# A change to a kernel

A Trainium2 kernel in Tile. Each change is traced through the code before it is run; then its result is given, and at the end why.

## The inputs

From the reference program:

~~~python
D_MODEL = 1024
BATCH = 1
SEQ = 1024
DEPTH = 1
DEC_BATCH = 1
DEC_SEQ = 64
PAST_LEN = 1024
CHUNK = 64
N_HEADS = 16
HEAD_DIM = 64
D_ATT = N_HEADS * HEAD_DIM
D_CONV = D_MODEL
CONV_W = 31
N_PAST_CHUNKS = 8
ATT_PAST = N_PAST_CHUNKS * CHUNK
REL_CLIP = 128
D_FF = 2816
FFN_W = 3
PLE_DIM = 256
N_IN = 2 * D_CONV + 3 * D_ATT + 2 * D_MODEL
SPLITS = [D_CONV, 2 * D_CONV, 2 * D_CONV + D_ATT, 2 * D_CONV + 2 * D_ATT, 2 * D_CONV + 3 * D_ATT]
EPS = 1e-6
NEG_INF = -1e30
kernel_name = "streaming_conformer_hybrid_step"
_first_inputs = setup_inputs
_narrow_inputs = setup_inputs
~~~

The reference program's inputs, by name, type and shape:

~~~text
x_prompt: float32 [1, 1024, 1024]
x_sample: float32 [1, 64, 1024]
p_prompt: float32 [1, 1, 1024, 256]
p_sample: float32 [1, 1, 64, 256]
cache_att_k: float32 [1, 1, 512, 16, 64]
cache_att_v: float32 [1, 1, 512, 16, 64]
state_conv: float32 [1, 1, 30, 1024]
state_ffn_conv: float32 [1, 1, 2, 2816]
norm_mix: float32 [1, 1024]
w_in: float32 [1, 1024, 7168]
conv_dw: float32 [1, 31, 1024]
conv_dw_b: float32 [1, 1024]
conv_ln_g: float32 [1, 1024]
conv_ln_b: float32 [1, 1024]
w_conv_out: float32 [1, 1024, 1024]
rel_table: float32 [1, 16, 257]
w_att_out: float32 [1, 1024, 1024]
b_gate: float32 [1, 2048]
w_out: float32 [1, 1024, 1024]
norm_ffn: float32 [1, 1024]
w_ffn_up: float32 [1, 1024, 5632]
ffn_dw: float32 [1, 3, 2816]
ffn_dw_b: float32 [1, 2816]
w_ffn_down: float32 [1, 2816, 1024]
norm_ple: float32 [1, 1024]
w_ple_gate: float32 [1, 1024, 1024]
w_ple_proj: float32 [1, 256, 1024]
norm_final: float32 [1024]
~~~

## The kernel

This version passes the check below. Parts that the changes do not touch are left out, as marked.

~~~python
from contextlib import ExitStack
import numpy as np
import concourse.bass as bass
import concourse.tile as tile
from concourse import mybir
from concourse._compat import with_exitstack
F32 = mybir.dt.float32
F32R = mybir.dt.float32r
AF = mybir.ActivationFunctionType
ALU = mybir.AluOpType
PSUM = bass.MemoryType.PSUM
DRAM = bass.MemoryType.DRAM
P = 128
D = 1024
KT = 8
SEQ = 1024
SMP = 64
T = SEQ + SMP
DFF = 2816
NF = DFF // P
NH = 16
PAST = 512
CW = 31
EPS = 1e-6
BIG = 1e30
GR = [(0, 384), (384, 384), (768, 320)]
CW_S = 2 * (CW - 1) + SEQ
UW = 1152
CCOL = SEQ + (CW - 1) + SMP
CGR = [(0, 384), (384, 384), (768, CCOL - 768)]
UPW = 2 + SEQ + 2 + SMP
PAIR = 2184
KW = SEQ + PAST + SMP
PCOLS = {}
_o = 0
for _n, _c in (("norm_mix", 8), ("conv_dw", 8 * CW), ("conv_dw_b", 8), ("conv_ln_g", 8), ("conv_ln_b", 8),
               ("b_gate", 16), ("norm_ffn", 8), ("ffn_dw", NF * 3), ("ffn_dw_b", NF), ("norm_ple", 8),
               ("norm_final", 8), ("state_conv", 8 * (CW - 1)), ("state_ffn", NF * 2)):
    PCOLS[_n] = _o
    _o += _c
NPAR = _o
@with_exitstack
def encoder_step(ctx: ExitStack, tc: tile.TileContext, I, O):
    nc = tc.nc
    dma_in = nc.sync.dma_start
    dma_st = nc.gpsimd.dma_start
    dma_act = nc.scalar.dma_start
    const = ctx.enter_context(tc.tile_pool(name="const", bufs=1))
    dram = ctx.enter_context(tc.tile_pool(name="dram", bufs=1, space=DRAM))
    wp = ctx.enter_context(tc.tile_pool(name="wp", bufs=2))
    xc = ctx.enter_context(tc.tile_pool(name="xc", bufs=8))
    ap_ = ctx.enter_context(tc.tile_pool(name="pa", bufs=8))
    ident = const.tile([P, P], F32, name="ident")
    cc = const.tile([P, NPAR + 4 * NF + 10], F32, name="cc")
# ... lines 55 to 57 left out
    ones, mhalf, sv, rv = cc[:, o:o + 1], cc[:, o + 1:o + 4], cc[:, o + 4:o + 7], cc[:, o + 7:o + 10]
    e_d = dram.tile([NH, 767], F32, name="e_d")
    f_d = [dram.tile([P, 767], F32, name="f_d") for _ in range(NH)]
    a_d = dram.tile([KT, P, 2, T], F32, name="a_d")
    s_d = dram.tile([16, P, T], F32, name="s_d")
    def pc(name, i):
        o = PCOLS[name] + i
        return par[:, o:o + 1]
# ... lines 66 to 70 left out
    def w_load():
        i = ws["loaded"]
        if i >= len(units):
            return
        src, k, _ = units[i]
        t = wp.tile([P, KT, P], F32, tag="raw", name="raw", bufs=2)
        dma_in(out=t[:, 0:k, :], in_=src)
        raws[i] = t
        ws["loaded"] += 1
    def w_split():
# ... lines 81 to 86 left out
        raw = raws.pop(i)
        if big:
            pool, tag = (ap_, "pair") if big == "a" else (bp_[0], "pb")
            hl = pool.tile([P, 2, KT, P], F32R, tag=tag, name="wbig")
        else:
            hl = wp.tile([P, 2, KT, P], F32R, tag="whl", name="whl", bufs=2)
# ... lines 93 to 97 left out
    def w_use():
        i = ws["used"]
        while ws["split"] <= i:
            w_split()
        ws["used"] += 1
        return hls.pop(i)
    def w_ahead(n=1):
        while ws["split"] < min(ws["used"] + n, len(units)):
            w_split()
        while ws["loaded"] < min(ws["split"] + 2, len(units)):
            w_load()
    def mm3(ps, hl, rhs, c0, n, K=KT, hook=None, wsel=None):
        wsel = wsel or (lambda hl, s, k: hl[:, s, k, :])
        for k in range(K):
            r = rhs[k]
            nc.tensor.matmul(ps, lhsT=wsel(hl, 0, k), rhs=r[:, 0, c0:c0 + n], start=(k == 0), stop=False)
            nc.tensor.matmul(ps, lhsT=wsel(hl, 0, k), rhs=r[:, 1, c0:c0 + n], start=False, stop=False)
            nc.tensor.matmul(ps, lhsT=wsel(hl, 1, k), rhs=r[:, 0, c0:c0 + n], start=False, stop=(k == K - 1))
            if hook is not None and k == K // 2 - 1:
                hook()
    def split_into(dst, c0, n, src, scale=1.0):
        nc.scalar.activation(out=dst[:, 0, c0:c0 + n], in_=src, func=AF.Copy, scale=scale)
        nc.vector.scalar_tensor_tensor(out=dst[:, 1, c0:c0 + n], in0=src, scalar=scale,
                                       in1=dst[:, 0, c0:c0 + n].bitcast(F32), op0=ALU.mult, op1=ALU.subtract)
    misc = [None]
    def norm_parts(srcs, gain, R, n, dst, c0, tmp):
        hn = {}
        for f in range(KT + 1):
            if f < KT:
                hn[f] = tmp()
                nc.vector.scalar_tensor_tensor(out=hn[f][:, 0:n], in0=srcs[f], scalar=pc(gain, f), in1=R[:, 0:n],
                                               op0=ALU.mult, op1=ALU.mult)
                nc.scalar.activation(out=dst[f][:, 0, c0:c0 + n], in_=hn[f][:, 0:n], func=AF.Copy)
            if f >= 1:
                nc.gpsimd.tensor_tensor(out=dst[f - 1][:, 1, c0:c0 + n], in0=hn[f - 1][:, 0:n],
                                        in1=dst[f - 1][:, 0, c0:c0 + n].bitcast(F32), op=ALU.subtract)
    def col_mean(acc_ap, n, name, add_eps, power):
        nt = (n + P - 1) // P
        ps = misc[0].tile([P, 512], F32, tag="m", name="st_ps")
        for t in range(nt):
            nc.tensor.matmul(ps[:, t:t + 1], lhsT=acc_ap[:, t * P:(t + 1) * P], rhs=ones, start=True, stop=True)
        nc.vector.tensor_scalar(out=sv[:, 0:nt], in0=ps[:, 0:nt], scalar1=EPS if add_eps else 0.0, scalar2=None,
                                op0=ALU.add)
        if power:
            nc.gpsimd.tensor_tensor(out=rv[:, 0:nt], in0=sv[:, 0:nt], in1=mhalf[:, 0:nt], op=ALU.pow)
            return rv
        return sv
    def spread(col, n):
        nt = (n + P - 1) // P
        ps = misc[0].tile([P, 512], F32, tag="m", name="sp_ps")
        for t in range(nt):
            nc.tensor.matmul(ps[:, t * P:(t + 1) * P], lhsT=col[:, t:t + 1].to_broadcast([P, P]), rhs=ident,
                             start=True, stop=True)
        return ps
    with tc.manual_schedule():
        order_1a = [("gb", 0), ("ga", 0), ("q", 0), ("k", 0), ("v", 0)]
        fill = [
            [("gb", 1), ("ga", 1), ("gb", 2), ("ga", 2)],
            [("gb", 3), ("ga", 3), ("s", 0), ("s", 1)],
            [("gb", 4), ("ga", 4), ("gb", 5), ("ga", 5)],
            [("gb", 6), ("ga", 6), ("s", 2), ("s", 3)],
            [("gb", 7), ("ga", 7), ("s", 4), ("s", 5)],
            [("s", 6), ("s", 7), ("s", 8)],
            [("s", 9), ("s", 10), ("s", 11)],
            [("s", 12), ("s", 13), ("s", 14)],
        ]
# ... lines 164 to 167 left out
        order_1a.append(("s", 15))
        base = {"ga": 0, "gb": 8, "q": 16, "k": 24, "v": 32, "s": 40}
        for kind, i in order_1a:
            units.append((w_in[base[kind] + i], KT, False))
        for f in range(8):
            units.append((I["w_conv_out"][f], KT, False))
        for f in range(8):
            units.append((I["w_att_out"][f], KT, False))
        for f in range(8):
            units.append((I["w_out"][f], KT, "a" if f >= 2 else False))
        chunks = [[0, 1, 2, 3, 4], [5, 6, 7, 8, 9], [10, 11, 12, 13, 14], [15, 16, 17, 18, 19], [20, 21]]
        for ci, ch in enumerate(chunks):
            for i in ch:
                units.append((w_up[i], KT, False))
                units.append((w_up[NF + i], KT, False))
                if ci > 0 and i == (ch[-1] if ci == len(chunks) - 1 else ch[0]):
# ... lines 184 to 190 left out
        hT = [ap_.tile([P, 2, T], F32R, tag="pair", name="hT") for _ in range(KT)]
        xt = [xc.tile([P, CCOL], F32, tag="xc", name="xt") for _ in range(KT)]
        for g, (c0, n) in enumerate(GR):
# ... lines 194 to 203 left out
        at = att.enter_context(tc.tile_pool(name="att", bufs=1))
        pjp = att.enter_context(tc.tile_pool(name="pj", bufs=2, space=PSUM))
        ps_s = att.enter_context(tc.tile_pool(name="ps_s", bufs=1, space=PSUM))
        ps_t = att.enter_context(tc.tile_pool(name="ps_t", bufs=1, space=PSUM))
        ps_o = att.enter_context(tc.tile_pool(name="ps_o", bufs=1, space=PSUM))
        ps_m = att.enter_context(tc.tile_pool(name="ps_m", bufs=1, space=PSUM))
        misc[0] = ps_m
        hd = {}
        def head_sum(g):
            c0, n = GR[g]
            acc = at.tile([P, 384], F32, tag="sg", name="acc", bufs=2)
# ... lines 215 to 217 left out
            for f in range(KT):
                if f == 0:
                    nc.scalar.activation(out=acc[:, 0:n], in_=xt[f][:, c0:c0 + n], func=AF.Square)
                else:
                    sq = at.tile([P, 640], F32, tag="s", name="sq", bufs=3)
                    nc.scalar.activation(out=sq[:, 0:n], in_=xt[f][:, c0:c0 + n], func=AF.Square)
                    nc.vector.tensor_tensor(out=acc[:, 0:n], in0=acc[:, 0:n], in1=sq[:, 0:n], op=ALU.add)
        def head_mean(g):
            hd[g] = col_mean(hd[g], GR[g][1], "mix", True, True)
        def head_parts(g):
            c0, n = GR[g]
            R = spread(hd[g], n)
            norm_parts([xt[f][:, c0:c0 + n] for f in range(KT)], "norm_mix", R, n, hT, c0,
                       lambda: at.tile([P, 640], F32, tag="s", name="hn", bufs=3))
        def head_small():
            rr = at.tile([NH, 257], F32, tag="kst", name="rr")
            dma_in(out=rr, in_=I["rel_rev"])
            et = at.tile([NH, 767], F32, tag="vst", name="et")
            nc.vector.tensor_scalar(out=et[:, 511:767], in0=rr[:, 0:256], scalar1=-1.0, scalar2=None, op0=ALU.mult)
            nc.vector.tensor_scalar(out=et[:, 0:511], in0=rr[:, 0:1].to_broadcast([NH, 511]), scalar1=-1.0,
                                    scalar2=None, op0=ALU.mult)
            dma_st(out=e_d, in_=et)
            for hh in range(NH):
                dma_st(out=f_d[hh], in_=e_d[hh:hh + 1, :].to_broadcast([P, 767]))
        bg = []
        debt = [0.0]
        def bg_tick(budget, most):
            debt[0] = min(debt[0] + budget, 2.5)
            while bg and debt[0] > 0 and most > 0:
                cost, fn = bg.pop(0)
                fn()
                debt[0] -= cost
                most -= 1
        c_t = {}
        u_t = {}
        def conv_jobs(f):
            st = {}
            def tap0():
                c_t[f] = xc.tile([P, CCOL], F32, tag="xc", name="c")
                u = u_t[f]
                nc.vector.tensor_scalar(out=c_t[f], in0=u[:, 0:CCOL], scalar1=pc("conv_dw", f * CW),
                                        scalar2=pc("conv_dw_b", f), op0=ALU.mult, op1=ALU.add)
            def tap(j):
                def go():
                    nc.vector.scalar_tensor_tensor(out=c_t[f], in0=u_t[f][:, j:j + CCOL],
                                                   scalar=pc("conv_dw", f * CW + j), in1=c_t[f],
                                                   op0=ALU.mult, op1=ALU.add)
                    if j == CW - 1:
                        u_t.pop(f)
                return go
            bg.append((0.7, tap0))
            for j in range(1, CW):
                bg.append((1.24, tap(j)))
            if f == KT - 1:
                ln_jobs()
        def ln_jobs():
            for gi, (c0, n) in enumerate(CGR):
                st = {}
                def a_add(f, c0=c0, n=n, st=st):
                    def go():
                        if f == 1:
                            st["acc"] = xc.tile([P, UW], F32, tag="u", name="lacc", bufs=2)
                            if n < 384:
                                nc.vector.memset(st["acc"][:, n:384], 0.0)
                            a = c_t[0][:, c0:c0 + n]
                        else:
                            a = st["acc"][:, 0:n]
                        nc.vector.tensor_tensor(out=st["acc"][:, 0:n], in0=a, in1=c_t[f][:, c0:c0 + n], op=ALU.add)
                    return go
                def a_mean(n=n, st=st):
                    st["mv"] = col_mean(st["acc"], n, "ln", False, False)
                def a_spread(key, n=n, st=st):
                    def go():
                        ps = spread(st[key], n)
                        st["B"] = at.tile([P, 384], F32, tag="lnb", name="lnb")
                        nc.scalar.activation(out=st["B"][:, 0:n], in_=ps[:, 0:n], func=AF.Copy)
                    return go
                def a_center(f, c0=c0, n=n, st=st):
                    def go():
                        c = c_t[f][:, c0:c0 + n]
                        nc.vector.tensor_tensor(out=c, in0=c, in1=st["B"][:, 0:n], op=ALU.subtract)
                    return go
                def a_sq(f, c0=c0, n=n, st=st):
                    def go():
                        c = c_t[f][:, c0:c0 + n]
                        if f == 0:
                            nc.scalar.activation(out=st["acc"][:, 0:n], in_=c, func=AF.Square)
                            st["sq"] = xc.tile([P, UW], F32, tag="u", name="lsq", bufs=2)
                        else:
                            o = 384 * (f % 2)
                            nc.scalar.activation(out=st["sq"][:, o:o + n], in_=c, func=AF.Square)
                            nc.vector.tensor_tensor(out=st["acc"][:, 0:n], in0=st["acc"][:, 0:n],
                                                    in1=st["sq"][:, o:o + n], op=ALU.add)
                    return go
                def a_rstd(n=n, st=st):
                    st["rv"] = col_mean(st["acc"], n, "ln", True, True)
                def a_norm(f, c0=c0, n=n, st=st):
                    def go():
                        c = c_t[f][:, c0:c0 + n]
                        nc.vector.tensor_tensor(out=c, in0=c, in1=st["B"][:, 0:n], op=ALU.mult)
                        nc.scalar.activation(out=c, in_=c, func=AF.Identity, scale=pc("conv_ln_g", f),
                                             bias=pc("conv_ln_b", f))
                        o = 384 * (f % 2)
                        nc.scalar.activation(out=st["sq"][:, o:o + n], in_=c, func=AF.Tanh)
                    return go
                def a_silu(f, c0=c0, n=n, st=st):
                    def go():
                        c = c_t[f][:, c0:c0 + n]
                        o = 384 * (f % 2)
                        nc.vector.scalar_tensor_tensor(out=c, in0=st["sq"][:, o:o + n], scalar=1.0, in1=c,
                                                       op0=ALU.add, op1=ALU.mult)
                    return go
                for f in range(1, KT):
                    bg.append((0.5, a_add(f)))
                bg.append((2.6, lambda: None))
                bg.append((2.6, a_mean))
                bg.append((2.6, a_spread("mv")))
                for f in range(KT + 1):
                    if f < KT:
                        bg.append((0.5, a_center(f)))
                    if f >= 1:
                        bg.append((0.6, a_sq(f - 1)))
                bg.append((2.6, lambda: None))
                bg.append((2.6, a_rstd))
                bg.append((2.6, a_spread("rv")))
                for f in range(KT):
                    bg.append((0.5, a_norm(f)))
                    if f >= 1:
                        bg.append((0.5, a_silu(f - 1)))
                bg.append((0.5, a_silu(KT - 1)))
        cur = {}
        pipe = []
        stages = {"s": [], "t": [], "pv": [], "at": []}
        def head_tiles(i):
            return cur[i]
        def step_S(st):
            i, p, h = st["i"], st["p"], st["h"]
            c = cur[i]
            smp = p == 8
            m = SMP if smp else P
            q0 = P * p
            if smp:
                n, k0, b0 = PAST + SMP, SEQ, 0
            else:
                k0 = max(0, P * p - PAST)
                n = P * p + P - k0
                b0 = 640 - n
            st.update(m=m, n=n, vb=(8 if smp else k0 // P), q0=q0)
            nh, w = (2, n // 2) if n > 512 else (1, n)
            ps = ps_s.tile([P, 2, 512], F32, tag="s", name="s_ps")
            hb = 64 * h
            for x in range(nh):
                a = k0 + x * w
                nc.tensor.matmul(ps[0:m, x, 0:w], lhsT=c["Q"][h][:, q0:q0 + m], rhs=c["K"][h][:, a:a + w],
                                 start=True, stop=False)
                nc.tensor.matmul(ps[0:m, x, 0:w], lhsT=c["QL"][hb:hb + 64, q0:q0 + m],
                                 rhs=c["K"][h][hb:hb + 64, a:a + w], start=False, stop=True)
            s = at.tile([P, 640], F32, tag="s", name="s", bufs=3)
            sm = at.tile([P, 2], F32, tag="sm", name="sm", bufs=4)
            nc.vector.tensor_tensor_reduce(
                out=s[0:m, 0:n].rearrange("p (x c) -> p x c", x=nh), in0=ps[0:m, 0:nh, 0:w],
                in1=c["bias"][h][0:m, b0:b0 + n].rearrange("p (x c) -> p x c", x=nh),
                scale=1.0, scalar=3e38, op0=ALU.add, op1=ALU.min, accum_out=sm[0:m, 0:1])
            nc.scalar.activation(out=s[0:m, 0:n], in_=s[0:m, 0:n], func=AF.Exp, scale=-1.0, bias=sm[0:m, 0:1],
                                 accum_out=sm[0:m, 1:2])
            st.update(s=s, sm=sm)
        def step_T(st):
            m, n, s = st["m"], st["n"], st["s"]
            nb = (n + P - 1) // P
            ps = ps_t.tile([P, 1024], F32, tag="t", name="t_ps")
            for b in range(nb):
                w = min(P, n - b * P)
                nc.tensor.transpose(ps[0:w, b * P:b * P + m], s[0:m, b * P:b * P + w], ident[0:m, 0:m])
            pt = at.tile([P, 640], F32, tag="pt", name="pt", bufs=2)
            if m == P:
                nc.scalar.activation(out=pt[:, 0:n], in_=ps[:, 0:n], func=AF.Copy)
            else:
                nc.scalar.activation(out=pt[:, 0:512].rearrange("p (b q) -> p b q", q=P)[:, :, 0:m],
                                     in_=ps[:, 0:512].rearrange("p (b q) -> p b q", q=P)[:, :, 0:m], func=AF.Copy)
                nc.scalar.activation(out=pt[0:64, 512:512 + m], in_=ps[0:64, 512:512 + m], func=AF.Copy)
            st.update(pt=pt, nb=nb)
        def step_PV(st):
            m, n, pt, h = st["m"], st["n"], st["pt"], st["h"]
            c = cur[st["i"]]
            o_ps = ps_o.tile([P, 512], F32, tag="o", name="o_ps")
            for b in range(st["nb"]):
                w = min(P, n - b * P)
                nc.tensor.matmul(o_ps[0:m, 0:64], lhsT=pt[0:w, b * P:b * P + m],
                                 rhs=c["v"][0:w, st["vb"] + b, h * 64:h * 64 + 64], start=(b == 0),
                                 stop=(b == st["nb"] - 1))
            rs = at.tile([P, 1], F32, tag="rs", name="rs", bufs=2)
            nc.vector.reciprocal(out=rs[0:m], in_=st["sm"][0:m, 1:2])
            if h == 0:
                c["o"] = at.tile([P, P], F32, tag="o", name="o", bufs=2)
            st["o"] = c["o"]
            nc.vector.tensor_scalar(out=c["o"][0:m, h * 64:h * 64 + 64], in0=o_ps[0:m, 0:64], scalar1=rs[0:m],
                                    scalar2=None, op0=ALU.mult)
        def step_AT(st):
            m = st["m"]
            ps = ps_m.tile([P, 512], F32, tag="m", name="at_ps")
            nc.tensor.transpose(ps[:, 0:m], st["o"][0:m, :], ident[0:m, 0:m])
            aT = at.tile([P, 2, P], F32R, tag="aT", name="aT", bufs=2)
            split_into(aT, 0, m, ps[:, 0:m])
            dma_st(out=a_d[st["i"]][:, :, st["q0"]:st["q0"] + m], in_=aT[:, :, 0:m].bitcast(F32))
        pe_bg = []
        def tick(budget=1.3):
            ready_at = list(stages["at"])
            if stages["pv"]:
                st = stages["pv"].pop(0)
                step_PV(st)
                if st["h"] == 1:
                    stages["at"].append(st)
            bg_tick(budget, 1)
            if stages["t"]:
                st = stages["t"].pop(0)
                step_T(st)
                stages["pv"].append(st)
            if pipe:
                st = pipe.pop(0)
                step_S(st)
                stages["t"].append(st)
            if ready_at:
                step_AT(stages["at"].pop(0))
            elif pe_bg:
                if pe_bg[0][0] <= 0:
                    pe_bg.pop(0)[1]()
                elif pe_bg:
                    pe_bg[0][0] -= 1
            bg_tick(0.0, 9)
        def load_head(i):
            c = cur[i]
            c["bias"] = []
            for h in range(2):
                b = at.tile([P, 640], F32, tag=f"bias{h}", name="bias")
                f0 = f_d[2 * i + h][0, 0:1]
                dma_in(out=b, in_=bass.AP(tensor=f0.tensor, offset=f0.offset + 127, ap=[[766, P], [1, 640]]))
                nc.gpsimd.memset(b[0:64, 576:640], BIG)
                nc.gpsimd.memset(b[64:128, 0:64], BIG)
                c["bias"].append(b)
        def kc_load(i):
            kc_t[i] = at.tile([P, 576], F32, tag="kst", name="kc")
            dma_in(out=kc_t[i][:, 0:PAST], in_=I["k_cache"][i])
        def kv_cache(i):
            c = cur[i]
            kc = kc_t.pop(i)
            for h in range(2):
                a = 64 * h
                nc.scalar.activation(out=c["K"][h][a:a + 64, SEQ:SEQ + PAST], in_=kc[a:a + 64, 0:PAST], func=AF.Copy)
            for h in range(2):
                a, b = (0, 64) if h == 0 else (64, 0)
                kt = c["K"][h]
                nc.vector.tensor_tensor(out=kt[b:b + 64, SEQ:SEQ + PAST], in0=kc[a:a + 64, 0:PAST],
                                        in1=kt[a:a + 64, SEQ:SEQ + PAST].bitcast(F32), op=ALU.subtract)
        kc_t = {}
        def segs(c0, n, base, sbase):
            out = []
            if c0 < SEQ:
                w = min(n, SEQ - c0)
                out.append((0, w, base + c0))
            if c0 + n > SEQ:
                w = c0 + n - SEQ
                out.append((n - w, w, sbase))
            return out
        def job_begin(kind, i):
            hl = w_use()
            if kind == "q":
                cur[i] = {"Q": [at.tile([P, T], F32R, tag=f"Q{h}", name="Q") for h in range(2)],
                          "QL": at.tile([P, T], F32R, tag="QL", name="QL")}
                load_head(i)
                kc_load(i)
            if kind == "k":
                cur[i]["K"] = [at.tile([P, KW], F32R, tag=f"K{h}", name="K") for h in range(2)]
                kv_cache(i)
            return hl
        def job(kind, i):
            hl = job_begin(kind, i)
            for g in range(3):
                job_group(kind, i, g, hl)
                if g == 0:
                    w_ahead(1)
        def job_group(kind, i, g, hl):
                c0, n = GR[g]
                ps_full = pjp.tile([P, 512], F32, tag="pj", name="pj")
                ps = ps_full[:, 0:n]
                mm3(ps, hl, hT, c0, n, hook=tick)
                if kind == "gb":
                    if g == 0:
                        u = xc.tile([P, UW], F32, tag="u", name="u", bufs=2)
                        u_t[i] = u
                        nc.gpsimd.memset(u[:, 0:CW - 1], 0.0)
                        o = PCOLS["state_conv"] + i * (CW - 1)
                        nc.gpsimd.tensor_copy(u[:, CW - 1 + SEQ:2 * (CW - 1) + SEQ], par[:, o:o + CW - 1])
                    for a, w, d in segs(c0, n, CW - 1, 2 * (CW - 1) + SEQ):
                        nc.scalar.activation(out=u_t[i][:, d:d + w], in_=ps[:, a:a + w], func=AF.Tanh, scale=0.5)
                elif kind == "ga":
                    u = u_t[i]
                    for a, w, d in segs(c0, n, CW - 1, 2 * (CW - 1) + SEQ):
                        nc.vector.scalar_tensor_tensor(out=u[:, d:d + w], in0=u[:, d:d + w], scalar=1.0,
                                                       in1=ps[:, a:a + w], op0=ALU.add, op1=ALU.mult)
                    if g == 2:
                        cst = at.tile([P, 2 * (CW - 1)], F32, tag="cst", name="cst")
                        nc.scalar.activation(out=cst[:, 0:30], in_=u[:, SEQ:SEQ + 30], func=AF.Copy, scale=0.5)
                        nc.scalar.activation(out=cst[:, 30:60], in_=u[:, CW_S + 64 - 30:CW_S + 64], func=AF.Copy,
                                             scale=0.5)
                        dma_act(out=O["conv_new"][:, i, :], in_=cst)
                        conv_jobs(i)
                elif kind == "s":
                    sg = at.tile([P, 384], F32, tag="sg", name="sg", bufs=2)
                    nc.scalar.activation(out=sg[:, 0:n], in_=ps, func=AF.Tanh, scale=0.5, bias=pc("b_gate", i))
                    dma_act(out=s_d[i][:, c0:c0 + n], in_=sg[:, 0:n])
                elif kind == "q":
# ... lines 529 to 541 left out
                elif kind == "k":
# ... lines 543 to 554 left out
                    if g == 1:
                        c["kst"] = at.tile([P, 576], F32, tag="kst", name="kst")
# ... lines 557 to 560 left out
                elif kind == "v":
                    c = cur[i]
                    if g == 0:
                        c["v"] = at.tile([P, 13, P], F32, tag="v", name="v")
                        c["vst"] = at.tile([P, T], F32, tag="vst", name="vst")
                        dma_in(out=c["v"][:, 8:12, :], in_=I["v_cache"][i])
                    nc.scalar.activation(out=c["vst"][:, c0:c0 + n], in_=ps, func=AF.Copy)
                    def vt(c=c, c0=c0, n=n, g=g):
                        tp = ps_m.tile([P, 512], F32, tag="m", name="v_ps")
# ... lines 570 to 591 left out
        for nm, w, fac in (("conv_dw", 8 * CW, 0.5), ("conv_ln_g", 8, 0.5), ("conv_ln_b", 8, 0.5),
                           ("b_gate", 16, 0.5), ("state_conv", 8 * (CW - 1), 2.0)):
            o = PCOLS[nm]
            nc.vector.tensor_scalar(out=par[:, o:o + w], in0=par[:, o:o + w], scalar1=fac, scalar2=None, op0=ALU.mult)
        head_sum(1)
        hb_, ha_ = job_begin("gb", 0), job_begin("ga", 0)
        job_group("gb", 0, 0, hb_)
        head_mean(1)
        head_parts(1)
        head_sum(2)
        job_group("ga", 0, 0, ha_)
        head_mean(2)
        job_group("gb", 0, 1, hb_)
        head_parts(2)
        job_group("ga", 0, 1, ha_)
        job_group("gb", 0, 2, hb_)
        job_group("ga", 0, 2, ha_)
        head_small()
        xt = None
        w_ahead(1)
        for kind, i in order_1a[2:-1]:
            job(kind, i)
        while pipe or stages["t"] or stages["pv"] or stages["at"] or pe_bg or bg:
            tick(5.0)
        job(*order_1a[-1])
        att.close()
        bp = ctx.enter_context(tc.tile_pool(name="pb", bufs=8))
        pj = ctx.enter_context(tc.tile_pool(name="pj2", bufs=6, space=PSUM))
        pm = ctx.enter_context(tc.tile_pool(name="pm2", bufs=2, space=PSUM))
        misc[0] = pm
        bp_[0] = bp
        def pjt():
            return pj.tile([P, 512], F32, tag="pj", name="pj")
        cs = []
        for f in range(KT):
            t = bp.tile([P, 2, T], F32R, tag="pb", name="cs")
            split_into(t, 0, SEQ, c_t[f][:, 0:SEQ])
            split_into(t, SEQ, SMP, c_t[f][:, CCOL - SMP:CCOL])
            cs.append(t)
        c_t.clear()
        tg_t = {}
        def load_tg(i):
            if i < 16:
                tg_t[i] = xc.tile([P, T], F32, tag="u", name="tg", bufs=2)
                dma_st(out=tg_t[i], in_=s_d[i])
# ... lines 637 to 639 left out
        for k in range(KT):
            t = ap_.tile([P, 2, T], F32R, tag="pair", name="aP")
# ... lines 642 to 644 left out
        for f in range(KT):
            hl = w_use()
            tg = tg_t.pop(f)
            t1.append(xc.tile([P, T], F32, tag="xc", name="t1"))
# ... lines 649 to 658 left out
        for f in range(KT):
            hl = w_use()
            tg = tg_t.pop(8 + f)
            mp = bp.tile([P, 2, T], F32R, tag="pb", name="mp")
# ... lines 663 to 673 left out
            x = xc.tile([P, T], F32, tag="xc", name="x")
# ... lines 675 to 677 left out
        acc3 = xc.tile([P, UW], F32, tag="u", name="acc3", bufs=2)
        tmp3 = xc.tile([P, UW], F32, tag="u", name="tmp3", bufs=2)
# ... lines 680 to 682 left out
        def tmp384():
            rot[0] = (rot[0] + 1) % 3
            return tmp3[:, 384 * rot[0]:384 * rot[0] + 384]
        clk = [0.0]
        def run_later(force=False):
            while later and (force or later[0][0] <= clk[0]):
                later.pop(0)[1]()
        def mmg(*a, K=KT, **kw):
            mm3(*a, K=K, **kw)
            clk[0] += 3 * K * 150
            run_later()
        def resid(f, c0, n, ps, first, g, pre=None):
            xv = xr[f][:, c0:c0 + n]
            nc.vector.tensor_tensor(out=xv, in0=xv, in1=ps if pre is None else pre, op=ALU.add)
            sumsq(f, c0, n, first, g)
        def sumsq(f, c0, n, first, g):
            xv = xr[f][:, c0:c0 + n]
            if first:
                nc.scalar.activation(out=accs[g][:, 0:n], in_=xv, func=AF.Square)
            else:
                sq = tmp384()
                nc.scalar.activation(out=sq[:, 0:n], in_=xv, func=AF.Square)
                nc.vector.tensor_tensor(out=accs[g][:, 0:n], in0=accs[g][:, 0:n], in1=sq[:, 0:n], op=ALU.add)
        def norm_to(g, gain, dst):
            c0, n = GR[g]
            st = {}
            def s1():
                st["rv"] = col_mean(accs[g], n, "n", True, True)
            def s2():
                R = spread(st["rv"], n)
                norm_parts([xr[f][:, c0:c0 + n] for f in range(KT)], gain, R, n, dst, c0, tmp384)
            later.append((clk[0] + 4500, s1))
            later.append((clk[0] + 8500, s2))
# ... lines 716 to 725 left out
        for g, (c0, n) in enumerate(GR):
# ... lines 727 to 737 left out
        def ffn_u_begin(i):
            ut = ap_.tile([P, PAIR], F32, tag="pair", name="ut")
            nc.gpsimd.memset(ut[:, 0:2], 0.0)
            o = PCOLS["state_ffn"] + 2 * i
            nc.gpsimd.tensor_copy(ut[:, 2 + SEQ:4 + SEQ], par[:, o:o + 2])
            return ut
        def ffn_u_evac(ut, ps, c0, n):
            for a, w, d in segs(c0, n, 2, 4 + SEQ):
                nc.scalar.activation(out=ut[:, d:d + w], in_=ps[:, a:a + w], func=AF.Copy)
        def ffn_u_end(i, ut):
            nc.gpsimd.tensor_copy(fst[:, i, 0:2], ut[:, SEQ:SEQ + 2])
            nc.gpsimd.tensor_copy(fst[:, i, 2:4], ut[:, UPW - 2:UPW])
            W = UPW - 2
            t = ut[:, UPW:UPW + W]
            nc.scalar.activation(out=t, in_=ut[:, 0:W], func=AF.Identity, scale=pc("ffn_dw", 3 * i),
                                 bias=pc("ffn_dw_b", i))
            for j in (1, 2):
                nc.vector.scalar_tensor_tensor(out=t, in0=ut[:, j:j + W], scalar=pc("ffn_dw", 3 * i + j), in1=t,
                                               op0=ALU.mult, op1=ALU.add)
            nc.scalar.activation(out=t, in_=t, func=AF.Gelu)
        def ffn_g_evac(i, ut, ps, c0, n):
            gp = g_t[i]
            for a, w, d in segs(c0, n, UPW, UPW + SEQ + 2):
                tv = ut[:, d:d + w]
                nc.vector.tensor_tensor(out=tv, in0=tv, in1=ps[:, a:a + w], op=ALU.mult)
                split_into(gp, c0 + a, w, tv)
        def ffn_pair(i):
            ut = ffn_u_begin(i)
            hu = w_use()
            if i == 0:
                hg = w_use()
                gp = ap_.tile([P, 2, T], F32R, tag="pair", name="gp")
                g_t[i] = gp
                pg = []
                for g in (0, 1):
                    c0, n = GR[g]
                    ps = pjt()
                    mmg(ps[:, 0:n], hu, h2, c0, n)
                    ffn_u_evac(ut, ps, c0, n)
                for g in (0, 1):
                    c0, n = GR[g]
                    ps = pjt()
                    mmg(ps[:, 0:n], hg, h2, c0, n)
                    pg.append(ps)
                c0, n = GR[2]
                ps = pjt()
                mmg(ps[:, 0:n], hu, h2, c0, n)
                ffn_u_evac(ut, ps, c0, n)
                ffn_u_end(i, ut)
                ps = pjt()
                mmg(ps[:, 0:n], hg, h2, c0, n)
                pg.append(ps)
                w_ahead(1)
                for g, (c0, n) in enumerate(GR):
                    ffn_g_evac(i, ut, pg[g], c0, n)
                return
            for g, (c0, n) in enumerate(GR):
                ps = pjt()
                mmg(ps[:, 0:n], hu, h2, c0, n)
                ffn_u_evac(ut, ps, c0, n)
                if g == 0:
                    w_ahead(1)
            ffn_u_end(i, ut)
            g_t[i] = ap_.tile([P, 2, T], F32R, tag="pair", name="gp")
            hg = w_use()
            for g, (c0, n) in enumerate(GR):
                ps = pjt()
                mmg(ps[:, 0:n], hg, h2, c0, n)
                ffn_g_evac(i, ut, ps, c0, n)
                if g == 0:
                    w_ahead(1)
        def ffn_down(ch):
            gs = [g_t.pop(i) for i in ch]
            for f in range(KT):
                hl = w_use()
                for g, (c0, n) in enumerate(GR):
                    ps = pjt()
                    mmg(ps[:, 0:n], hl, gs, c0, n, K=len(ch))
                    xv = xr[f][:, c0:c0 + n]
                    nc.vector.tensor_tensor(out=xv, in0=xv, in1=ps[:, 0:n], op=ALU.add)
                    if g == 0:
                        w_ahead(1)
        pP, wpp, h3 = [], [], []
        def ple_prep():
            praw = bp.tile([P, 2, T], F32, tag="pb", name="praw")
            dma_st(out=praw, in_=I["p"])
            wraw = bp.tile([P, KT, 2, P], F32, tag="pb", name="wraw")
            dma_st(out=wraw, in_=I["w_ple_proj"])
            for k in range(2):
                t = bp.tile([P, 2, T], F32R, tag="pb", name="pP")
                split_into(t, 0, T, praw[:, k, :])
                pP.append(t)
            wpp.extend(bp.tile([P, KT, 2, P], F32R, tag="pb", name="wpp") for _ in range(2))
            nc.scalar.activation(out=wpp[0], in_=wraw, func=AF.Copy)
            nc.vector.tensor_tensor(out=wpp[1], in0=wraw, in1=wpp[0].bitcast(F32), op=ALU.subtract)
        for ci, ch in enumerate(chunks):
            for i in ch:
                ffn_pair(i)
                if ci > 0 and i == (ch[-1] if ci == len(chunks) - 1 else ch[0]):
                    if ci == len(chunks) - 1:
                        ple_prep()
                    ffn_down(chunks[ci - 1])
        dma_st(out=O["ffn_new"], in_=fst)
        gs = [g_t.pop(i) for i in chunks[-1]]
        rows = [w_use() for _ in chunks[-1]]
        h3.extend([ap_.tile([P, 2, T], F32R, tag="pair", name="h3") for _ in range(6)])
        h3.extend([bp.tile([P, 2, T], F32R, tag="pb", name="h3") for _ in range(2)])
        for g, (c0, n) in enumerate(GR):
            for f in range(KT):
                ps = pjt()
                mmg(ps[:, 0:n], rows, gs, c0, n, K=2, wsel=lambda r, s, k, f=f: r[k][:, s, f, :])
                resid(f, c0, n, ps[:, 0:n], f == 0, g)
            norm_to(g, "norm_ple", h3)
            if g == 0:
                w_ahead(1)
        def fin(g):
            c0, n = GR[g]
            st = {}
            def s1():
                st["rv"] = col_mean(accs[g], n, "n", True, True)
            def s2():
                R = spread(st["rv"], n)
                for f in range(KT):
                    xv = xr[f][:, c0:c0 + n]
                    nc.vector.scalar_tensor_tensor(out=xv, in0=xv, scalar=pc("norm_final", f), in1=R[:, 0:n],
                                                   op0=ALU.mult, op1=ALU.mult)
                    dma_in(out=O["y"][:, f, c0:c0 + n], in_=xv)
# ... lines 865 to 890 left out
_OUTS = {
# ... lines 892 to 894 left out
def kernel(**inputs):
# ... lines 896 to 898 left out
    def fm(x):
        t = x.reshape(x.shape[0], -1, P)
        return t.transpose(2, 1, 0)
    def wt(w):
        k, n = w.shape
        return w.reshape(k // P, P, n // P, P).transpose(2, 1, 0, 3)
    def pv(v):
        return v.reshape(-1, P).T
    xall = np.concatenate([a["x_prompt"][0], a["x_sample"][0]], axis=0)
# ... lines 908 to 928 left out
    I = {k[3:]: nc.dram_tensor(k, v.shape, mybir.dt.from_np(v.dtype), kind="ExternalInput").ap()
         for k, v in ins.items()}
    O = {k: nc.dram_tensor(f"out_{k}", s, F32, kind="ExternalOutput").ap() for k, s in _OUTS.items()}
# ... lines 932 to 950 left out
~~~

## The check

Each version is built for the chip and then run in the instruction-level simulator with its race detector on. The run must end, and the outputs must be finite and agree with the reference within bounds. A version can fail by a data race, a semaphore race, a deadlock, NaN or inf, wrong values, a read of memory that it has not written, or a refusal by the build. The simulator fills memory that was never written with NaN and refuses most reads of bytes that still belong to an earlier tile. Tile gives a tile its slot at its first write; tiles of one tag take their slots in the order in which the code first writes them, while other ready work may be reordered; a deadlock over slots is found when the kernel is built.

## Change 1, to the kernel above

~~~diff
--- before.py
+++ after.py
@@ -31,6 +31,7 @@
 UPW = 2 + SEQ + 2 + SMP
 PAIR = 2184
 KW = SEQ + PAST + SMP
+RATIO = 0.45
 PCOLS = {}
 _o = 0
 for _n, _c in (("norm_mix", 8), ("conv_dw", 8 * CW), ("conv_dw_b", 8), ("conv_ln_g", 8), ("conv_ln_b", 8),
@@ -153,11 +154,11 @@
         order_1a = [("gb", 0), ("ga", 0), ("q", 0), ("k", 0), ("v", 0)]
         fill = [
             [("gb", 1), ("ga", 1), ("gb", 2), ("ga", 2)],
-            [("gb", 3), ("ga", 3), ("s", 0), ("s", 1)],
-            [("gb", 4), ("ga", 4), ("gb", 5), ("ga", 5)],
-            [("gb", 6), ("ga", 6), ("s", 2), ("s", 3)],
-            [("gb", 7), ("ga", 7), ("s", 4), ("s", 5)],
-            [("s", 6), ("s", 7), ("s", 8)],
+            [("s", 0), ("s", 1), ("gb", 3), ("ga", 3)],
+            [("s", 2), ("s", 3), ("gb", 4), ("ga", 4)],
+            [("s", 4), ("s", 5), ("gb", 5), ("ga", 5)],
+            [("s", 6), ("s", 7), ("gb", 6), ("ga", 6)],
+            [("gb", 7), ("ga", 7), ("s", 8)],
             [("s", 9), ("s", 10), ("s", 11)],
             [("s", 12), ("s", 13), ("s", 14)],
         ]
@@ -271,80 +272,101 @@
             if f == KT - 1:
                 ln_jobs()
         def ln_jobs():
-            for gi, (c0, n) in enumerate(CGR):
-                st = {}
-                def a_add(f, c0=c0, n=n, st=st):
-                    def go():
-                        if f == 1:
-                            st["acc"] = xc.tile([P, UW], F32, tag="u", name="lacc", bufs=2)
-                            if n < 384:
-                                nc.vector.memset(st["acc"][:, n:384], 0.0)
-                            a = c_t[0][:, c0:c0 + n]
-                        else:
-                            a = st["acc"][:, 0:n]
-                        nc.vector.tensor_tensor(out=st["acc"][:, 0:n], in0=a, in1=c_t[f][:, c0:c0 + n], op=ALU.add)
-                    return go
-                def a_mean(n=n, st=st):
-                    st["mv"] = col_mean(st["acc"], n, "ln", False, False)
-                def a_spread(key, n=n, st=st):
-                    def go():
-                        ps = spread(st[key], n)
-                        st["B"] = at.tile([P, 384], F32, tag="lnb", name="lnb")
-                        nc.scalar.activation(out=st["B"][:, 0:n], in_=ps[:, 0:n], func=AF.Copy)
-                    return go
-                def a_center(f, c0=c0, n=n, st=st):
-                    def go():
-                        c = c_t[f][:, c0:c0 + n]
-                        nc.vector.tensor_tensor(out=c, in0=c, in1=st["B"][:, 0:n], op=ALU.subtract)
-                    return go
-                def a_sq(f, c0=c0, n=n, st=st):
-                    def go():
-                        c = c_t[f][:, c0:c0 + n]
-                        if f == 0:
-                            nc.scalar.activation(out=st["acc"][:, 0:n], in_=c, func=AF.Square)
-                            st["sq"] = xc.tile([P, UW], F32, tag="u", name="lsq", bufs=2)
-                        else:
-                            o = 384 * (f % 2)
-                            nc.scalar.activation(out=st["sq"][:, o:o + n], in_=c, func=AF.Square)
-                            nc.vector.tensor_tensor(out=st["acc"][:, 0:n], in0=st["acc"][:, 0:n],
-                                                    in1=st["sq"][:, o:o + n], op=ALU.add)
-                    return go
-                def a_rstd(n=n, st=st):
-                    st["rv"] = col_mean(st["acc"], n, "ln", True, True)
-                def a_norm(f, c0=c0, n=n, st=st):
-                    def go():
-                        c = c_t[f][:, c0:c0 + n]
-                        nc.vector.tensor_tensor(out=c, in0=c, in1=st["B"][:, 0:n], op=ALU.mult)
-                        nc.scalar.activation(out=c, in_=c, func=AF.Identity, scale=pc("conv_ln_g", f),
-                                             bias=pc("conv_ln_b", f))
-                        o = 384 * (f % 2)
-                        nc.scalar.activation(out=st["sq"][:, o:o + n], in_=c, func=AF.Tanh)
-                    return go
-                def a_silu(f, c0=c0, n=n, st=st):
-                    def go():
-                        c = c_t[f][:, c0:c0 + n]
-                        o = 384 * (f % 2)
-                        nc.vector.scalar_tensor_tensor(out=c, in0=st["sq"][:, o:o + n], scalar=1.0, in1=c,
-                                                       op0=ALU.add, op1=ALU.mult)
-                    return go
-                for f in range(1, KT):
-                    bg.append((0.5, a_add(f)))
-                bg.append((2.6, lambda: None))
-                bg.append((2.6, a_mean))
-                bg.append((2.6, a_spread("mv")))
-                for f in range(KT + 1):
-                    if f < KT:
-                        bg.append((0.5, a_center(f)))
-                    if f >= 1:
-                        bg.append((0.6, a_sq(f - 1)))
-                bg.append((2.6, lambda: None))
-                bg.append((2.6, a_rstd))
-                bg.append((2.6, a_spread("rv")))
-                for f in range(KT):
-                    bg.append((0.5, a_norm(f)))
-                    if f >= 1:
-                        bg.append((0.5, a_silu(f - 1)))
-                bg.append((0.5, a_silu(KT - 1)))
+            st = {}
+            NT = (CCOL + P - 1) // P
+            def add(f):
+                def go():
+                    if f == 1:
+                        st["acc"] = xc.tile([P, UW], F32, tag="u", name="lacc", bufs=2)
+                        nc.vector.memset(st["acc"][:, CCOL:UW], 0.0)
+                    a = c_t[0] if f == 1 else st["acc"][:, 0:CCOL]
+                    nc.vector.tensor_tensor(out=st["acc"][:, 0:CCOL], in0=a, in1=c_t[f], op=ALU.add)
+                return go
+            def mean(power):
+                def go():
+                    ps = misc[0].tile([P, 512], F32, tag="m", name="st_ps")
+                    for t in range(NT):
+                        nc.tensor.matmul(ps[:, t:t + 1], lhsT=st["acc"][:, t * P:(t + 1) * P], rhs=ones, start=True,
+                                         stop=True)
+                    st["v"] = at.tile([P, 12], F32, tag="lv", name="lv", bufs=3)
+                    nc.vector.tensor_scalar(out=st["v"][:, 0:NT], in0=ps[:, 0:NT], scalar1=EPS if power else 0.0,
+                                            scalar2=None, op0=ALU.add)
+                    if power:
+                        r = at.tile([P, 12], F32, tag="lv", name="lr", bufs=3)
+                        h = at.tile([P, 12], F32, tag="lv", name="lh", bufs=3)
+                        nc.gpsimd.memset(h, -0.5)
+                        nc.gpsimd.tensor_tensor(out=r[:, 0:NT], in0=st["v"][:, 0:NT], in1=h[:, 0:NT], op=ALU.pow)
+                        st["v"] = r
+                return go
+            def spr(g):
+                def go():
+                    if g == 0:
+                        st["B"] = at.tile([P, UW], F32, tag="lnb", name="lnb")
+                    ps = misc[0].tile([P, 512], F32, tag="m", name="sp_ps")
+                    for t in range(3):
+                        nc.tensor.matmul(ps[:, t * P:(t + 1) * P],
+                                         lhsT=st["v"][:, 3 * g + t:3 * g + t + 1].to_broadcast([P, P]), rhs=ident,
+                                         start=True, stop=True)
+                    nc.scalar.activation(out=st["B"][:, 384 * g:384 * g + 384], in_=ps[:, 0:384], func=AF.Copy)
+                return go
+            def center(f):
+                return lambda: nc.vector.tensor_tensor(out=c_t[f], in0=c_t[f], in1=st["B"][:, 0:CCOL],
+                                                       op=ALU.subtract)
+            def square(f):
+                def go():
+                    if f == 0:
+                        st["sq"] = xc.tile([P, UW], F32, tag="u", name="lsq", bufs=2)
+                    out = st["acc"] if f == 0 else st["sq"]
+                    nc.scalar.activation(out=out[:, 0:CCOL], in_=c_t[f], func=AF.Square)
+                return go
+            def add2(f):
+                return lambda: nc.vector.tensor_tensor(out=st["acc"][:, 0:CCOL], in0=st["acc"][:, 0:CCOL],
+                                                       in1=st["sq"][:, 0:CCOL], op=ALU.add)
+            def scale(f):
+                return lambda: nc.vector.tensor_tensor(out=c_t[f], in0=c_t[f], in1=st["B"][:, 0:CCOL], op=ALU.mult)
+            def affine(f):
+                def go():
+                    nc.scalar.activation(out=c_t[f], in_=c_t[f], func=AF.Identity, scale=pc("conv_ln_g", f),
+                                         bias=pc("conv_ln_b", f))
+                    st["th"] = st["sq"] if f % 2 else st["acc"]
+                    nc.scalar.activation(out=st["th"][:, 0:CCOL], in_=c_t[f], func=AF.Tanh)
+                return go
+            def silu(f):
+                def go():
+                    th = st["sq"] if f % 2 else st["acc"]
+                    nc.vector.scalar_tensor_tensor(out=c_t[f], in0=th[:, 0:CCOL], scalar=1.0, in1=c_t[f],
+                                                   op0=ALU.add, op1=ALU.mult)
+                return go
+            def wait(t):
+                bg.append((t, lambda: None))
+            for f in range(1, KT):
+                bg.append((1.24, add(f)))
+            wait(2.5)
+            bg.append((2.0, mean(False)))
+            wait(1.0)
+            for g in range(3):
+                bg.append((1.5, spr(g)))
+            wait(1.0)
+            for f in range(KT + 2):
+                if f < KT:
+                    bg.append((1.24, center(f)))
+                if f >= 3:
+                    bg.append((1.24, add2(f - 2)))
+                if 1 <= f <= KT:
+                    bg.append((0.3, square(f - 1)))
+            wait(2.5)
+            bg.append((2.5, mean(True)))
+            wait(2.0)
+            for g in range(3):
+                bg.append((1.5, spr(g)))
+            wait(1.0)
+            for f in range(KT + 2):
+                if f < KT:
+                    bg.append((1.24, scale(f)))
+                if f >= 2:
+                    bg.append((1.24, silu(f - 2)))
+                if 1 <= f <= KT:
+                    bg.append((0.3, affine(f - 1)))
         cur = {}
         pipe = []
         stages = {"s": [], "t": [], "pv": [], "at": []}
@@ -373,7 +395,7 @@
                 nc.tensor.matmul(ps[0:m, x, 0:w], lhsT=c["QL"][hb:hb + 64, q0:q0 + m],
                                  rhs=c["K"][h][hb:hb + 64, a:a + w], start=False, stop=True)
             s = at.tile([P, 640], F32, tag="s", name="s", bufs=3)
-            sm = at.tile([P, 2], F32, tag="sm", name="sm", bufs=4)
+            sm = at.tile([P, 3], F32, tag="sm", name="sm", bufs=6)
             nc.vector.tensor_tensor_reduce(
                 out=s[0:m, 0:n].rearrange("p (x c) -> p x c", x=nh), in0=ps[0:m, 0:nh, 0:w],
                 in1=c["bias"][h][0:m, b0:b0 + n].rearrange("p (x c) -> p x c", x=nh),
@@ -405,13 +427,13 @@
                 nc.tensor.matmul(o_ps[0:m, 0:64], lhsT=pt[0:w, b * P:b * P + m],
                                  rhs=c["v"][0:w, st["vb"] + b, h * 64:h * 64 + 64], start=(b == 0),
                                  stop=(b == st["nb"] - 1))
-            rs = at.tile([P, 1], F32, tag="rs", name="rs", bufs=2)
+            rs = st["sm"][:, 2:3]
             nc.vector.reciprocal(out=rs[0:m], in_=st["sm"][0:m, 1:2])
             if h == 0:
                 c["o"] = at.tile([P, P], F32, tag="o", name="o", bufs=2)
             st["o"] = c["o"]
-            nc.vector.tensor_scalar(out=c["o"][0:m, h * 64:h * 64 + 64], in0=o_ps[0:m, 0:64], scalar1=rs[0:m],
-                                    scalar2=None, op0=ALU.mult)
+            nc.scalar.activation(out=c["o"][0:m, h * 64:h * 64 + 64], in_=o_ps[0:m, 0:64], func=AF.Copy,
+                                 scale=rs[0:m])
         def step_AT(st):
             m = st["m"]
             ps = ps_m.tile([P, 512], F32, tag="m", name="at_ps")
@@ -420,15 +442,22 @@
             split_into(aT, 0, m, ps[:, 0:m])
             dma_st(out=a_d[st["i"]][:, :, st["q0"]:st["q0"] + m], in_=aT[:, :, 0:m].bitcast(F32))
         pe_bg = []
-        def tick(budget=1.3):
-            ready_at = list(stages["at"])
+        def tick(base=1.95):
+            spent = base
+            if stages["pv"]:
+                spent += 0.213 * stages["pv"][0]["nb"]
+            if len(stages["t"]) > 1 or (stages["t"] and not pipe):
+                spent += 0.107 * ((stages["t"][0]["n"] + P - 1) // P)
+            if pipe:
+                spent += 0.5
+            ready_at = bool(stages["at"])
             if stages["pv"]:
                 st = stages["pv"].pop(0)
                 step_PV(st)
                 if st["h"] == 1:
                     stages["at"].append(st)
-            bg_tick(budget, 1)
-            if stages["t"]:
+            bg_tick(RATIO * spent, 1)
+            if len(stages["t"]) > 1 or (stages["t"] and not pipe):
                 st = stages["t"].pop(0)
                 step_T(st)
                 stages["pv"].append(st)
@@ -502,6 +531,8 @@
                 mm3(ps, hl, hT, c0, n, hook=tick)
                 if kind == "gb":
                     if g == 0:
+                        while i - 2 in u_t:
+                            bg.pop(0)[1]()
                         u = xc.tile([P, UW], F32, tag="u", name="u", bufs=2)
                         u_t[i] = u
                         nc.gpsimd.memset(u[:, 0:CW - 1], 0.0)
@@ -612,7 +643,7 @@
         for kind, i in order_1a[2:-1]:
             job(kind, i)
         while pipe or stages["t"] or stages["pv"] or stages["at"] or pe_bg or bg:
-            tick(5.0)
+            tick()
         job(*order_1a[-1])
         att.close()
         bp = ctx.enter_context(tc.tile_pool(name="pb", bufs=8))
@@ -806,7 +837,7 @@
                 ffn_g_evac(i, ut, ps, c0, n)
                 if g == 0:
                     w_ahead(1)
-        def ffn_down(ch):
+        def ffn_down(ch, extra=None):
             gs = [g_t.pop(i) for i in ch]
             for f in range(KT):
                 hl = w_use()
@@ -817,26 +848,29 @@
                     nc.vector.tensor_tensor(out=xv, in0=xv, in1=ps[:, 0:n], op=ALU.add)
                     if g == 0:
                         w_ahead(1)
+                if extra is not None:
+                    next(extra, None)
         pP, wpp, h3 = [], [], []
         def ple_prep():
             praw = bp.tile([P, 2, T], F32, tag="pb", name="praw")
             dma_st(out=praw, in_=I["p"])
             wraw = bp.tile([P, KT, 2, P], F32, tag="pb", name="wraw")
             dma_st(out=wraw, in_=I["w_ple_proj"])
+            yield
             for k in range(2):
                 t = bp.tile([P, 2, T], F32R, tag="pb", name="pP")
                 split_into(t, 0, T, praw[:, k, :])
                 pP.append(t)
+                yield
             wpp.extend(bp.tile([P, KT, 2, P], F32R, tag="pb", name="wpp") for _ in range(2))
             nc.scalar.activation(out=wpp[0], in_=wraw, func=AF.Copy)
             nc.vector.tensor_tensor(out=wpp[1], in0=wraw, in1=wpp[0].bitcast(F32), op=ALU.subtract)
+            yield
         for ci, ch in enumerate(chunks):
             for i in ch:
                 ffn_pair(i)
                 if ci > 0 and i == (ch[-1] if ci == len(chunks) - 1 else ch[0]):
-                    if ci == len(chunks) - 1:
-                        ple_prep()
-                    ffn_down(chunks[ci - 1])
+                    ffn_down(chunks[ci - 1], ple_prep() if ci == len(chunks) - 1 else None)
         dma_st(out=O["ffn_new"], in_=fst)
         gs = [g_t.pop(i) for i in chunks[-1]]
         rows = [w_use() for _ in chunks[-1]]
~~~

### Trace

1. The diff in order.
 - `RATIO = 0.45` is new.
 - `fill` rows 1 to 5 are reordered.
 - `ln_jobs` goes from three column groups to one pass over `CCOL`. It touches tag `u` (`lacc`, `lsq`), `lnb` widened to `UW`, new tag `lv` with 3 slots, and PSUM tag `m`.
 - `sm` becomes `[P, 3]` with 6 slots. `rs` moves into its column 2, and the output scaling moves to ScalarE.
 - `tick` gets a new budget and holds back `step_T`.
 - `gb` drains `bg` before taking a new `u`.
 - The final drain calls `tick()`.
 - `ffn_down` steps `ple_prep`, now a generator, which touches tag `pb`.

2. `fill`. Row lengths before are 4,4,4,4,4,3,3,3, and after they are the same. Jobs gb/ga 1 to 7 and s 0 to 14 each appear once, and every gb precedes its ga. Units are built from `order_1a`, so weights follow the new order. The interleaving lines are left out, but the row lengths they see do not change.

3. Tag `u`, two slots. Question: can u(i) be first written while taps of u(i-2) are not yet emitted? At gb 2, group 0, `while i - 2 in u_t: bg.pop(0)[1]()` runs. Conv 0's jobs were appended at ga 0, group 2, and the tap with `j == CW - 1` pops `u_t[0]`. Conv jobs are first in, first out, so the loop ends before `bg` empties. At gb 7 it drains conv 5. At gb 1, key -1 is absent. The cycle is closed off for every i. `lacc` is taken after conv 7's last tap, as is `lsq`, so both slots can be released.

4. LayerNorm ranges. CCOL = 1024+30+64 = 1118, so NT = 9 and 9*128 = 1152 = UW. `add(1)` zeroes `acc[:, 1118:1152]` and writes 0:1118. The mean's last lhsT is 1024:1152, all written. `square(0)` rewrites only 0:1118, so the zero tail survives for the second mean. `spr` reads v columns 3g+t, from 0 to 8, and all are written. B receives 0:384, 384:768 and 768:1152. Columns 9 to 11 of `lv` are never read. The lambdas take f as a parameter, so no late binding goes wrong.

5. Tag `lv`: four tiles on three slots. First writes are v (first mean), v (second), h (memset), r (pow). The tile r needs a slot, and the first v was last read in `spr(2)` of the first round, already emitted. There is no cycle. r is read by the second `spr` round only. h is -0.5 in all 12 columns, and the base is variance plus EPS, positive, so there is no NaN.

6. Squares pipeline. f=1: center1, square0 into acc. f=2: center2, square1 into sq. f=3: center3, add2(1), square2. f=8: add2(6), square7. f=9: add2(7). Each sq is consumed before it is overwritten, and 1 to 7 are all added. The second loop has affine0 into acc at f=1; silu0 then affine1 into sq at f=2; silu1 then affine2 into acc at f=3; silu7 at f=9. The tanh buffers alternate and each is read before reuse. acc is first overwritten after `mean(True)` read it. The second `lnb` tile follows center7, the last reader of the first. Values match the grouped form.

7. PSUM tag `m`: each matmul starts and stops by itself on disjoint columns. The Trainium skill's PSUM page says first_mm clears bits over the bank and not the data, so earlier columns stay.

8. `tick`. Steady state has t = [x,y]: T(x), then S(z), giving [y,z]. Starting from an empty t, S adds one, the next tick skips T and S adds a second, and then T runs. When `pipe` empties, T runs on every tick. So PV comes one tick later than before. Live `s` tiles at a new S: y and z, with x already transposed, so 3 slots suffice. `sm` lives from S(k) to PV at k+3, about four tiles against six. `pt`: PV precedes T within a tick, so two slots suffice. `o`: AT follows one tick after the h=1 PV, the tick in which the next `o` is written, so two slots hold. Keys `nb` and `n` are set by T and S before the budget reads them.

9. Next head's single-slot tiles. Is `v` of head i+1 taken before PV of head i? The pipe's filling lines are left out. If head i's last S is out by q group 0, its PV is three ticks later, while v group 0 is six groups later. S itself keeps one per tick as before. A later PV also cannot outrun the `vt` transposes. This closes as far as the printed lines reach.

10. Drain loop. The budget is at least 0.45*1.95 = 0.88 per tick, and the largest cost is 2.5. Debt becomes positive again after a few ticks, so the loop ends.

11. `rs`. Reciprocal writes sm column 2 on VectorE. ScalarE then reads PSUM and takes `rs[0:m]` as a per-partition scale. The ScalarE page allows scale as a `[128,1]` pointer operand and a PSUM source. Columns 0 and 1 are untouched. Whether the builder accepts a pointer scale with `Copy` is not shown to be refused.

12. SBUF per partition, in bytes. const 512+3168; wp 8192+16384; xc 8*4480+2*4608 = 45056; pair 8*8736 = 69888; together 143200. att: sg 3072, s 7680, kst 2304, vst 4352, lnb 4608, sm 192, lv 192, pt 5120, o 1024, aT 2048, bias 5120, Q 8704, QL 4352, K 12800, cst 256, v 6656 = 68480. Total 211680 against about 208 KiB. About 1,200 bytes remain for any unseen tag. The later phase has pb 69632, total 212832, unchanged and larger.

13. `ple_prep`. `next` is called after each f, eight times, and the generator finishes within the first five; the default absorbs the end. All of pP and wpp are made by f=3, before `h3`. praw and wraw are first written after `ffn_pair(21)`, the last visible user of h2. pb then holds praw, wraw, two pP, two wpp and two h3, which is eight, with praw and wraw released early. Any `wbig` in between needs the room that praw and wraw release. No cycle appears.

14. Weighing. No fault was found. The riskiest accesses are the new `u` first writes, closed by `while i - 2 in u_t`, and the tail of `acc`, closed by the memset of `CCOL:UW`. Residual risk is the margin of about 1,200 bytes and the unseen lines that fill the pipe. The forecast is a pass.

Verdict before the run: it passes the check (chance of passing: 76 in 100).

### Result

The version passed the check.

## Why change 1 passed

A near version deadlocked:

~~~text
DeadlockException: Deadlock detected!
Tile u_2109 (needed by I-2110, InstMemset from kernel.py::536) is waiting for a slot of tag 'u' (without tag= or offset=, a tile's tag is its name) of pool 'xc' (bufs=2); all of that tag's slots are held by u_1405, u_938.
Tile raw_2128 (needed by I-2129, InstDMACopy from kernel.py::78) is waiting for a slot of tag 'raw' (without tag= or offset=, a tile's tag is its name) of pool 'wp' (bufs=2); all of that tag's slots are held by raw_1891, raw_1995.
If the tiles on a line above must be live at the same time, raise bufs= for their tag or give some of them another tag.
  line 964, in kernel: with tile.TileContext(nc) as tc:
~~~

From that version to this one:

~~~diff
--- before.py
+++ after.py
@@ -155,9 +155,9 @@
         fill = [
             [("gb", 1), ("ga", 1), ("gb", 2), ("ga", 2)],
-            [("gb", 3), ("ga", 3), ("s", 0), ("s", 1)],
-            [("gb", 4), ("ga", 4), ("gb", 5), ("ga", 5)],
-            [("gb", 6), ("ga", 6), ("s", 2), ("s", 3)],
-            [("gb", 7), ("ga", 7), ("s", 4), ("s", 5)],
-            [("s", 6), ("s", 7), ("s", 8)],
+            [("s", 0), ("s", 1), ("gb", 3), ("ga", 3)],
+            [("s", 2), ("s", 3), ("gb", 4), ("ga", 4)],
+            [("s", 4), ("s", 5), ("gb", 5), ("ga", 5)],
+            [("s", 6), ("s", 7), ("gb", 6), ("ga", 6)],
+            [("gb", 7), ("ga", 7), ("s", 8)],
             [("s", 9), ("s", 10), ("s", 11)],
             [("s", 12), ("s", 13), ("s", 14)],
@@ -351,8 +351,8 @@
                 if f < KT:
                     bg.append((1.24, center(f)))
+                if f >= 3:
+                    bg.append((1.24, add2(f - 2)))
                 if 1 <= f <= KT:
                     bg.append((0.3, square(f - 1)))
-                if f >= 3:
-                    bg.append((1.24, add2(f - 2)))
             wait(2.5)
             bg.append((2.5, mean(True)))
@@ -532,4 +532,6 @@
                 if kind == "gb":
                     if g == 0:
+                        while i - 2 in u_t:
+                            bg.pop(0)[1]()
                         u = xc.tile([P, UW], F32, tag="u", name="u", bufs=2)
                         u_t[i] = u
~~~

The weak point is tag `u` of pool `xc`, with `bufs=2`. Each `gb` job first-writes a new `u` by memset, while the taps that read `u_t[i - 2]` may still be unissued closures in `bg`. A slot is released only after all its readers. If those taps come later in the code than the memset, the memset waits on them, and under `manual_schedule()`, which fixes each engine's order, they can stand behind work that waits for the new `u`.

The code closes this with `while i - 2 in u_t: bg.pop(0)[1]()`, placed before the `xc.tile` call. The last tap, `j == CW - 1`, runs `u_t.pop(f)`, so every reader of the old `u` is issued before the new one is written. `bg` is first in, first out, so conv i-2 is reached in order.

The near version lacked that loop, and its message shows the result: `u_2109`, needed by an `InstMemset`, waits while both slots are held by `u_1405` and `u_938`. The blocked `raw_2128` is likely a consequence. The reordered `fill` puts two more `s` jobs between `ga` i-2 and `gb` i for i from 3 to 5, four more for i = 6, and leaves i = 7 as it was, which lets ticks issue more taps, but it guarantees nothing; the loop does. The `add2` hunk concerns another fault, which the message does not report: with `square(f - 1)` ahead of `add2(f - 2)`, `square(2)` overwrites `sq` before `add2(1)` has read it. The order without the loop was not run. The rule, that under `manual_schedule()` the two slots here need the older readers not to stand behind work that waits for the new `u`, comes from the message, the stated slot rules and that fixed order.

On a chip. No chip run of this version is shown, and a pass in the simulator leaves that open.

The trace in hindsight. The forecast was right. Step 3 decided it: it asked whether u(i) can be first written before the taps of u(i-2) are issued, and closed that with the drain loop, the very line the near version lacks. The recount gives 1118 columns, nine lhsT blocks, 211680 bytes in the attention phase and 212832 in the later one. Step 9 rested on the left-out lines that fill `pipe`, and step 12 on tags in left-out lines. The pass settles in the build and simulator that the space fits, that `Copy` with a pointer scale is accepted, and that the delayed PV causes no slot cycle.

To carry over. When work that reads a rotating tile is deferred in a host-side queue and its budget or order changes, check that every reader of the tile `bufs` generations back is issued before the code's next first write of that tag.
